# A change to a kernel

A Trainium2 kernel in Tile. Each change is traced through the code before it is run; then its result is given, and at the end why.

## The inputs

From the reference program:

~~~python
D_MODEL = 1024
BATCH = 1
SEQ = 1024
DEPTH = 1
CHUNK = 64
EPS = 1e-6
D_MIX = D_MODEL
D_A = D_MIX // 2
A_HEADS = 4
A_HEAD_DIM = D_A // A_HEADS
GMLP_BLOCK = 128
D_B = D_MIX - D_A
B_HEADS = 4
B_KEY_DIM = D_B // B_HEADS
B_VAL_DIM = D_B // B_HEADS
D_BK = B_HEADS * B_KEY_DIM
D_BV = B_HEADS * B_VAL_DIM
D_IN = 2 * D_A + 2 * D_BK + 2 * D_BV
N_GROUPS = 4
EXPERTS_PER_GROUP = 8
N_EXPERTS = N_GROUPS * EXPERTS_PER_GROUP
TOP_K_IN_GROUP = 2
D_EXPERT = D_MODEL // 2
MOE_BLOCK = 256
kernel_name = "hybrid_gmlp_hgrn2_hiermoe_block"
_drawn_inputs = setup_inputs
def setup_inputs(seed: int = 0) -> dict:
    key = jax.random.key(seed)
    ks = jax.random.split(key, 20)
    nrm = jax.random.normal
    f32 = jnp.float32
    d = D_MODEL
    return {
        "x": nrm(ks[0], (BATCH, SEQ, d), f32),
        "norm1_gain": 1.0 + 0.05 * nrm(ks[1], (DEPTH, d), f32),
        "w_in": nrm(ks[2], (DEPTH, d, D_IN), f32) * d ** -0.5,
        "gmlp_v_gain": 1.0 + 0.05 * nrm(ks[3], (DEPTH, D_A), f32),
        "gmlp_w_s": nrm(ks[4], (DEPTH, A_HEADS, GMLP_BLOCK, GMLP_BLOCK), f32) * 0.5 * GMLP_BLOCK ** -0.5,
        "gmlp_b_s": 1.0 + 0.1 * nrm(ks[5], (DEPTH, A_HEADS, GMLP_BLOCK), f32),
        "hgrn_lower_bounds": 0.1 * nrm(ks[6], (DEPTH + 1, D_BK), f32),
        "hgrn_out_gain": 1.0 + 0.05 * nrm(ks[7], (DEPTH, D_BV), f32),
        "w_out": nrm(ks[8], (DEPTH, D_MIX, d), f32) * D_MIX ** -0.5,
        "norm2_gain": 1.0 + 0.05 * nrm(ks[9], (DEPTH, d), f32),
        "w_group_router": nrm(ks[10], (DEPTH, d, N_GROUPS), f32) * d ** -0.5,
        "b_group_router": 0.01 * nrm(ks[11], (DEPTH, N_GROUPS), f32),
        "w_expert_router": nrm(ks[12], (DEPTH, d, N_EXPERTS), f32) * d ** -0.5,
        "b_expert_router": 0.01 * nrm(ks[13], (DEPTH, N_EXPERTS), f32),
        "w_gate": nrm(ks[14], (DEPTH, N_EXPERTS, d, D_EXPERT), f32) * d ** -0.5,
        "w_up": nrm(ks[15], (DEPTH, N_EXPERTS, d, D_EXPERT), f32) * d ** -0.5,
        "w_down": nrm(ks[16], (DEPTH, N_EXPERTS, D_EXPERT, d), f32) * D_EXPERT ** -0.5,
        "final_gain": 1.0 + 0.05 * nrm(ks[17], (d,), f32),
    }
def setup_inputs(seed=0):
    import zlib
    import numpy as np
    out = dict(_drawn_inputs(seed))
    spreads = {}
    factors = {'gmlp_v_gain': 3.264,
     'hgrn_lower_bounds': 4.891,
     'b_group_router': 8.0,
     'b_expert_router': 3.679}
    for name, (base, spread) in spreads.items():
        noise = np.random.default_rng([zlib.crc32(name.encode()), seed]).standard_normal(out[name].shape)
        drawn = base * np.exp(spread * noise) if base else spread * noise
        out[name] = __import__('jax').numpy.asarray(drawn.astype(out[name].dtype))
    for name, factor in factors.items():
        out[name] = (out[name] * factor).astype(out[name].dtype)
    return out
~~~

## The kernel

This version passes the check below. Parts that the changes do not touch are left out, as marked.

~~~python
from contextlib import ExitStack
import concourse.bass as bass
import concourse.tile as tile
from concourse import mybir
from concourse.bass import ds
from concourse._compat import with_exitstack
F32 = mybir.dt.float32
F32R = mybir.dt.float32r
BF16 = mybir.dt.bfloat16
I32 = mybir.dt.int32
AF = mybir.ActivationFunctionType
OP = mybir.AluOpType
AX = mybir.AxisListType
PSUM = bass.MemoryType.PSUM
DRAM = bass.MemoryType.DRAM
P = 128
S = 1024
D = 1024
KT = D // P
NT = S // P
DIN = 3072
CH = 64
H = 4
NE = 32
NG = 4
EPG = 8
FE = 512
SLOTS = 128
CAP = S + SLOTS
MAXOV = 2 * S // SLOTS + NE
NONE = 4096
FIXED = 3
BOUNDS = (14, 6, 5)
STEP0 = 96
LATE = 4
NRAW = 10
ORDER = (4, 9, 0, 1, 5, 6, 2, 3, 7, 8)
NXG = 6
AHEAD = 3
EPS = 1e-6
def rows(ap, first, n):
    return ap[first:first + n, :]
@with_exitstack
def body(ctx, tc, x, norm1_gain, w_in, v_gain, w_s, b_s, lower, out_gain, w_out, norm2_gain,
         w_gr, b_gr, w_er, b_er, w_gate, w_up, w_down, final_gain, out):
    nc = tc.nc
    V, A, T, G = nc.vector, nc.scalar, nc.tensor, nc.gpsimd
    x2, out2 = x[0], out[0]
    w_in2, w_out2 = w_in[0], w_out[0]
    wg3, wu3, wd3 = w_gate[0], w_up[0], w_down[0]
    def bc(src, n):
        return bass.AP(tensor=src.tensor, offset=src.offset, ap=[[0, P], [1, n]])
    dram = ctx.enter_context(tc.tile_pool(name="dram", bufs=1, space=DRAM))
    n2_d = dram.tile([S, D], F32, name="n2_d")
    tab_d = dram.tile([NE * CAP, 4], I32, name="tab_d")
    h_d = dram.tile([S, D], F32, name="h_d")
    consts = ctx.enter_context(tc.tile_pool(name="consts", bufs=1, side="left"))
    def const(shape, dt, name):
        return consts.tile(shape, dt, name=name)
    ident = const([P, P], F32, "ident")
    V.memset(ident, 1.0)
    G.affine_select(ident, ident, pattern=[[1, P]], compare_op=OP.is_equal, fill=0.0, base=0, channel_multiplier=-1)
    upto = const([P, P], I32, "upto")
    V.memset(upto, 1)
    G.affine_select(upto, upto, pattern=[[1, P]], compare_op=OP.is_ge, fill=0, base=0, channel_multiplier=-1)
    before_f = const([P, P], F32, "before_f")
    V.memset(before_f, 1.0)
    G.affine_select(before_f, before_f, pattern=[[1, P]], compare_op=OP.is_gt, fill=0.0, base=0, channel_multiplier=-1)
    before = const([P, P], BF16, "before")
# ... lines 70 to 73 left out
    V.memset(ones_f, 1.0)
    eps = const([P, 1], F32, "eps")
    V.memset(eps, EPS)
    down8 = const([P, EPG], F32, "down8")
    G.iota(down8, pattern=[[-1, EPG]], base=EPG, channel_multiplier=0, allow_small_or_imprecise_dtypes=True)
    base_row = const([P, NE], F32, "base_row")
    G.iota(base_row, pattern=[[CAP, NE]], base=0, channel_multiplier=0, allow_small_or_imprecise_dtypes=True)
    vg = const([P, 512], F32, "vg")
    og = const([P, 512], F32, "og")
# ... lines 83 to 85 left out
    def load_consts():
        nc.gpsimd.dma_start(vg, bc(v_gain, 512))
        nc.gpsimd.dma_start(og, bc(out_gain, 512))
        nc.gpsimd.dma_start(bs.rearrange("p a b -> p (a b)"), bc(b_s, 512))
        nc.gpsimd.dma_start(wr[:, :, 0:NG], w_gr[0].rearrange("(k p) c -> p k c", p=P))
        nc.gpsimd.dma_start(wr[:, :, NG:], w_er[0].rearrange("(k p) c -> p k c", p=P))
        nc.gpsimd.dma_start(rb[:, 0:NG], bc(b_gr, NG))
        nc.gpsimd.dma_start(rb[:, NG:], bc(b_er, NE))
    pay = const([P, NT, 2, 4], I32, "pay")
    G.iota(pay[:, :, :, 0], pattern=[[P, NT], [0, 2]], base=0, channel_multiplier=1)
    V.memset(pay[:, :, :, 1], 0)
    V.memset(pay[:, :, :, 3], 0)
    psum = ExitStack()
    ps = psum.enter_context(tc.tile_pool(name="ps", bufs=1, space=PSUM))
    def bank(tag, bufs=1, dt=F32):
        return ps.tile([P, 512], dt, name=tag, tag=tag, bufs=bufs)
    wstack = ExitStack()
    wpool = wstack.enter_context(tc.tile_pool(name="wpool", bufs=9, side="left"))
    mhi, mlo = {}, {}
    def mix_tiles(ks, **how):
        for half in range(2):
            pool = wstack.enter_context(tc.tile_pool(name=f"mix{ks[0]}{half}", bufs=1, side="left", **how))
            for k in ks:
                mhi[k, half] = pool.tile([P, 512], F32R, name=f"mhi{k}{half}")
                mlo[k, half] = pool.tile([P, 512], F32R, name=f"mlo{k}{half}")
    mix_tiles(range(H, 2 * H))
    hpa = wstack.enter_context(tc.tile_pool(name="hpa", bufs=1, side="left"))
    n1stack = ExitStack()
    n1pool = n1stack.enter_context(tc.tile_pool(name="n1pool", bufs=1, side="right"))
    nh = n1pool.tile([P, KT, S], F32R, name="nh")
    nl = n1pool.tile([P, KT, S], F32R, name="nl")
    hst = ExitStack()
    hp = hst.enter_context(tc.tile_pool(name="hp", bufs=1, side="left"))
    def split(hi, lo, raw, gain=None):
        if gain is None:
            A.copy(hi, raw)
            V.tensor_tensor(lo, raw, hi.bitcast(F32), op=OP.subtract)
        else:
            A.mul(hi, raw, gain)
            V.scalar_tensor_tensor(lo, raw, gain, hi.bitcast(F32), op0=OP.mult, op1=OP.subtract)
    def load_part(tiles, src, part, gains, ks=range(KT)):
        for k in ks:
            r = wpool.tile([P, 256], F32, name="wraw", bufs=6)
            nc.sync.dma_start(r, src(k))
            hi = wpool.tile([P, 256], F32R, name="whi" + part)
            lo = wpool.tile([P, 256], F32R, name="wlo" + part)
            split(hi, lo, r, lt[:, k:k + 1] if gains else None)
            tiles.append((hi, lo))
    def cols(w, width, c0, gap=256, n=1):
        def f(k):
            return bass.AP(tensor=w.tensor, offset=w.offset + k * P * width + c0,
                           ap=[[width, P]] + ([[gap, n]] if n > 1 else []) + [[1, 256 // n]])
        return f
    srcs = [dict(T=cols(w_in2, DIN, 1024 + h * P, 512, 2), N=cols(w_in2, DIN, 2048 + h * P, 512, 2)) for h in range(H)]
    srcs += [dict(T=cols(w_in2, DIN, p * 256), N=cols(w_in2, DIN, 512 + p * 256)) for p in range(2)]
    srcs += [dict(T=cols(w_out2, D, 0), N=cols(w_out2, D, 256))]
    chunks = [dict() for _ in srcs]
    def load(c, part, **how):
        if c < len(srcs):
            load_part(chunks[c].setdefault(part, []), srcs[c][part], part, c < H + 2, **how)
    def rstd(ss, n, pool, name, w):
        r = pool.tile([P, w], F32, name=name)
        A.activation(r, ss, AF.Sqrt, bias=eps, scale=1.0 / n)
        V.reciprocal(r, r)
        return r
    xts, n1s = {}, {}
    def norm_front(t):
        sq = hp.tile([P, D], F32, name="n1", tag=("ki", "b")[t % 2])
        ss = hp.tile([P, 1], F32, name="ss", bufs=2)
        A.activation(sq, xts[t], AF.Square, accum_out=ss)
        r = rstd(ss, D, hp, "rs", 1)
        V.tensor_scalar(sq, xts[t], r, None, op0=OP.mult)
        n1s[t] = sq
        x_load(t + 3)
    def norm_back(t):
        for half in range(2):
            pt = bank("tp", 2).rearrange("p (a b) -> p a b", a=4)
            for k in range(4):
                T.transpose(pt[:, k, :], n1s[t][:, (4 * half + k) * P:(4 * half + k + 1) * P], ident)
            hi = nh[:, 4 * half:4 * half + 4, t * P:(t + 1) * P]
            split(hi, nl[:, 4 * half:4 * half + 4, t * P:(t + 1) * P], pt)
    def mm3(acc, k, n, lh, ll, rh, rl):
        T.matmul(acc, lh, rh, start=k == 0, stop=False)
        T.matmul(acc, lh, rl, start=False, stop=False)
        T.matmul(acc, ll, rh, start=False, stop=k == n - 1)
    def proj_t(chunk, b):
        accs = [bank("acc", 4) for _ in range(2)]
        for k in range(KT):
            hi, lo = chunk["T"][k]
            cs = slice(b * P, b * P + P)
            for half in range(2):
                ts = slice(512 * half, 512 * half + 512)
                mm3(accs[half], k, KT, hi[:, cs], lo[:, cs], nh[:, k, ts], nl[:, k, ts])
        return accs
    def proj_n(chunk, t, between=None):
        acc = bank("acc", 4)[:, :256]
        for k in range(KT):
            hi, lo = chunk["N"][k]
            ts = slice(P * t, P * t + P)
            mm3(acc, k, KT, nh[:, k, ts], nl[:, k, ts], hi, lo)
            if between and k == KT // 2 - 1:
                between()
        return acc
    nats = {}
    def naturals(h):
        nats[h] = hp.tile([P, NT, 2, P], F32, name="nat")
        for t in range(NT):
            acc = proj_n(chunks[h], t)
            A.copy(nats[h][:, t], acc)
    man0 = ExitStack()
    man0.enter_context(tc.manual_schedule())
    def x_load(t):
        if t < NT:
            xts[t] = hp.tile([P, D], F32, name="xt", tag=("qe", "ke", "gs")[t % 3])
            (nc.sync if t == 0 else nc.gpsimd).dma_start(xts[t], rows(x2, t * P, P))
    x_load(0)
    l8 = hp.tile([24, P], F32, name="l8", tag="ko")
    nc.sync.dma_start(l8[0:8], norm1_gain[0].rearrange("(k p) -> k p", p=P))
    nc.sync.dma_start(l8[8:16], norm2_gain[0].rearrange("(k p) -> k p", p=P))
    nc.sync.dma_start(l8[16:24], lower.rearrange("l (h p) -> (l h) p", p=P))
    lp = bank("tp", 2)
    T.transpose(lp[:, :24], l8, ident[:24, :24])
# ... lines 208 to 212 left out
    A.activation(hp.tile([P, 1], F32, name="warm"), eps, AF.Sqrt)
# ... lines 214 to 219 left out
    nats[0] = hp.tile([P, NT, 2, P], F32, name="nat")
    for t in range(NT):
        acc = proj_n(chunks[0], t, (lambda: norm_back(t + 1)) if t + 1 < NT else None)
        if t + 2 < NT:
            norm_front(t + 2)
        load(0, "T", ks=[t])
        A.copy(nats[0][:, t], acc)
    load_consts()
    man0.close()
    load(1, "N")
    fill = hp.tile([P, 288], I32, name="fill", tag="tot")
    V.memset(fill, NONE)
    n = NE * CAP * 4 // (P * 288)
    for i in range(n):
        nc.gpsimd.dma_start(tab_d.rearrange("(i p r) c -> i p (r c)", p=P, i=n)[i], fill)
    V.tensor_tensor(wr, wr, g2c[:, :, None].to_broadcast([P, KT, NG + NE]), op=OP.mult)
    lm = hp.tile([P, H], F32, name="lm")
    V.tensor_tensor(lm, lbr[:, 0], lbr[:, 1], op=OP.max)
# ... lines 238 to 240 left out
    V.tensor_tensor(lm, lbr[:, 0], lbr[:, 1], op=OP.add)
    V.reciprocal(lm, lm)
    lb = hp.tile([P, H], F32, name="lb")
    V.tensor_tensor(lb, lbr[:, 0], lm, op=OP.mult)
    lb1 = hp.tile([P, H], F32, name="lb1")
    V.tensor_scalar(lb1, lb, -1.0, 1.0, op0=OP.mult, op1=OP.add)
    wst = const([P, H, P], F32, "wst")
    ws_n = hp.tile([P, H, P], F32, name="ws_n", tag="kn", bufs=2)
    nc.gpsimd.dma_start(ws_n, w_s[0].rearrange("g i j -> i g j"))
    wsp = bank("tp", 2).rearrange("p (a b) -> p a b", a=H)
    for g in range(H):
# ... lines 252 to 256 left out
    for i in range(2):
        s_t = hp.tile([P, 4, P], F32, name=f"sc{i}")
        V.memset(s_t, 0.0)
        sc.append(s_t)
    def head(h, natural_first):
        chunk = chunks[h]
        kk = hpa.tile([P, S], F32, name="kk")
        q = hpa.tile([P, S], F32, name="q")
        accs = proj_t(chunk, 1)
        for half in range(2):
            A.activation(kk[:, 512 * half:512 * half + 512], accs[half], AF.Sigmoid)
        accs = proj_t(chunk, 0)
        for half in range(2):
# ... lines 270 to 277 left out
        b = hp.tile([P, S], F32, name="b")
# ... lines 279 to 284 left out
        tot = hp.tile([P, S // 8], F32, name="tot")
# ... lines 286 to 295 left out
        ke = hp.tile([P, S], F32, name="ke")
        V.tensor_tensor(ke.rearrange("p (c i) -> p c i", i=CH), bc64,
                        bc64[:, :, CH // 2 - 1:CH // 2].to_broadcast([P, S // CH, CH]), op=OP.subtract)
        qe = hp.tile([P, S], F32, name="qe")
        A.activation(qe, ke, AF.Exp)
        V.tensor_tensor(qe, q, qe, op=OP.mult)
        A.activation(ke, ke, AF.Exp, scale=-1.0)
        V.tensor_tensor(ke, kk, ke, op=OP.mult)
        qo = hp.tile([P, NT, CH], F32, name="qo")
        A.activation(qo, b2[:, :, 1], AF.Exp)
        V.tensor_tensor(qo, qo, q2[:, :, 1], op=OP.mult)
        ko = hp.tile([P, NT, CH], F32, name="ko")
# ... lines 308 to 312 left out
        ki = hp.tile([P, S], F32, name="ki")
# ... lines 314 to 316 left out
        V.tensor_tensor(ki, kk, ki, op=OP.mult)
        A.activation(b, b, AF.Exp)
        dec = hp.tile([P, NT], F32, name="dec")
        V.tensor_copy(dec, bt[:, :, P - 1])
        V.tensor_tensor(b, q, b, op=OP.mult)
        gs = hp.tile([P, NT, P], F32, name="gs")
# ... lines 323 to 325 left out
        on = hp.tile([P, NT, P], F32, name="on")
        state = None
        for half in range(2):
            kn = hp.tile([P, 4, P], F32, name="kn", bufs=2)
# ... lines 330 to 343 left out
            for j in range(2):
                ou = bank("ou").rearrange("p (a b) -> p a b", a=4)
                for i in range(2 * j, 2 * j + 2):
# ... lines 347 to 355 left out
                    new = hp.tile([P, P], F32, name="state", bufs=2)
# ... lines 357 to 363 left out
        sq = hp.tile([P, NT, P], F32, name="sq", tag="qe")
        A.activation(sq, on, AF.Square)
        ss = hp.tile([P, NT], F32, name="ss8")
        V.tensor_reduce(ss, sq, axis=AX.X, op=OP.add)
# ... lines 368 to 370 left out
        for half in range(2):
# ... lines 372 to 380 left out
    gp = gst.enter_context(tc.tile_pool(name="gp", bufs=1, side="left", reuse_waits="tile"))
    for p in range(2):
        chunk = chunks[H + p]
        gvs = []
        for half in range(2):
            gvt = hpa.tile([P, 4, 2, P], F32, name="gv", tag=("kk", "q")[half])
            gvs.append(gvt)
        ss = consts.tile([P, NT * 2], F32, name="ssv")
        for t in range(NT):
# ... lines 390 to 392 left out
            for g in range(2):
                s_ = consts.tile([P, P], F32, name="scr", bufs=2)
# ... lines 395 to 404 left out
        ms = {}
        for half in range(2):
            for g in range(2):
# ... lines 408 to 411 left out
                m = gp.tile([P, 4, P], F32, name="m", bufs=4)
                V.tensor_tensor(m, mp, bs[:, None, gg, :].to_broadcast([P, 4, P]), op=OP.add)
                ms[half, g] = m
        for g in range(2):
            gg = 2 * p + g
            accs = proj_t(chunk, g)
            for half in range(2):
                u = gp.tile([P, 512], F32, name="u", bufs=2)
# ... lines 420 to 426 left out
    c2p = c2st.enter_context(tc.tile_pool(name="c2p", bufs=1, side="right", reuse_waits="tile"))
    rst = ExitStack()
    rp = rst.enter_context(tc.tile_pool(name="rp", bufs=1, side="right", reuse_waits="tile"))
    g2 = rp.tile([P, D], F32, name="g2")
    nc.scalar.dma_start(g2, bc(norm2_gain, D))
    korder = [4, 5, 6, 7, 0, 1, 2, 3]
    asum = rp.tile([P, NE], BF16, name="asum", bufs=2)
    V.memset(asum, 0.0)
    scatters = []
    spacer = rp.tile([1, 1], F32, name="spacer")
    def oproj_mm(t, c, part, acc):
        ts = slice(P * (t % 4), P * (t % 4) + P)
        for j in range(4 * part, 4 * part + 4):
            k = korder[j]
            mh, ml = mhi[k, t // 4][:, ts], mlo[k, t // 4][:, ts]
            if c == 1:
                mm3(acc, j, KT, mh, ml, *wo1[k])
            else:
                mm3(acc, j, KT, mh, ml, *chunks[6]["N"][k])
    def oproj_t(t, acc):
        ts = slice(P * (t % 4), P * (t % 4) + P)
        for j, k in enumerate(korder):
            mm3(acc, j, KT, mhi[k, t // 4][:, ts], mlo[k, t // 4][:, ts], *chunks[6]["T"][k])
    def small(w, name, dt=F32):
        return rp.tile([P, w], dt, name=name, bufs=2)
    def first_max(vals, n, name):
        mx = small(1, name + "m")
        V.tensor_reduce(mx, vals, axis=AX.X, op=OP.max)
        oh = small(n, name + "o")
        V.scalar_tensor_tensor(oh, vals, mx, down8[:, 0:n], op0=OP.is_equal, op1=OP.mult)
        m2 = small(1, name + "n")
        V.tensor_reduce(m2, oh, axis=AX.X, op=OP.max)
        V.tensor_scalar(oh, oh, m2, None, op0=OP.is_equal)
        return mx, oh
    def route_logits(t, ht, hT, r):
        lg = bank("sp")[:, :NG + NE]
        for k in range(KT):
            T.matmul(lg, hT[:, k], wr[:, k], start=k == 0, stop=k == KT - 1)
        L = small(NG + NE, "L")
        V.scalar_tensor_tensor(L, lg, r, rb, op0=OP.mult, op1=OP.add)
        gl = L[:, 0:NG]
        gm, goh = first_max(gl, NG, "g")
        sel = rp.tile([P, NG, EPG], F32, name="sel", bufs=2)
        gob = goh[:, :, None].to_broadcast([P, NG, EPG])
        V.tensor_tensor(sel, L[:, NG:].rearrange("p (g e) -> p g e", g=NG), gob, op=OP.mult)
        el = small(EPG, "el")
        V.tensor_reduce(el, sel.rearrange("p g e -> p e g"), axis=AX.X, op=OP.add)
        m1, o1 = first_max(el, EPG, "a")
        el2 = small(EPG, "el2")
        V.scalar_tensor_tensor(el2, o1, -3.0e38, el, op0=OP.mult, op1=OP.add)
        m2, o2 = first_max(el2, EPG, "b")
        ex = small(NG + 1, "ex")
        V.tensor_scalar(ex[:, 0:NG], gl, gm, None, op0=OP.subtract)
        V.tensor_tensor(ex[:, NG:NG + 1], m2, m1, op=OP.subtract)
        A.activation(ex, ex, AF.Exp)
        A.activation(small(1, "warm"), eps, AF.Sqrt)
        oh = []
        for i, o in enumerate((o1, o2)):
            full = rp.tile([P, NG, EPG], F32, name=f"full{i}", bufs=2)
            V.tensor_tensor(full, gob, o[:, None, :].to_broadcast([P, NG, EPG]), op=OP.mult)
            oh.append(full.rearrange("p g e -> p (g e)"))
        at = small(NE, "at", BF16)
        V.tensor_tensor(at, oh[0], oh[1], op=OP.add)
        return ex, oh, at
    def route_rank(t, asum, ex, oh, at):
        rk = bank("ou")[:, :NE]
        T.matmul(rk, before, at, start=True, stop=False)
        T.matmul(rk, ones, asum, start=False, stop=True)
        new = rp.tile([P, NE], BF16, name="asum", bufs=2)
        V.tensor_tensor(new, asum, at, op=OP.add)
        w = small(4, "w")
        V.tensor_reduce(w[:, 0:1], ex[:, 0:NG], axis=AX.X, op=OP.add)
        V.tensor_scalar(w[:, 1:2], ex[:, NG:NG + 1], 1.0, None, op0=OP.add)
        V.reciprocal(w[:, 0:2], w[:, 0:2])
        pf = pay.bitcast(F32)
        V.tensor_tensor(pf[:, t, 0, 2:3], w[:, 0:1], w[:, 1:2], op=OP.mult)
        V.tensor_tensor(pf[:, t, 1, 2:3], pf[:, t, 0, 2:3], ex[:, NG:NG + 1], op=OP.mult)
        row = small(NE, "row")
        V.tensor_tensor(row, rk, base_row, op=OP.add)
        for i in range(2):
            scr = small(NE, "scr2")
            rf = small(1, f"rf{i}")
            V.scalar_tensor_tensor(scr, oh[i], 1.0, row, op0=OP.mult, op1=OP.mult, accum_out=rf)
            ri = small(1, f"ri{i}", I32)
            V.tensor_copy(ri, rf)
            G.memset(spacer, 0.0)
            st = nc.gpsimd.indirect_dma_start(
                out=tab_d[:, :], out_offset=bass.IndirectOffsetOnAxis(ap=ri[:, :1], axis=0),
                in_=pay[:, t, i, :], in_offset=None)
            for other in scatters:
                tc.declare_no_dep(st.ins, other.ins, reason="every row is written once")
            scatters.append(st)
        return new
    man = ExitStack()
    man.enter_context(tc.manual_schedule())
    wo1 = []
    for k in range(0, KT, 2):
        r = rp.tile([P, 2, 512], F32, name="woraw", tag=("hT", "n2")[k // 2 % 2], bufs=2)
        nc.sync.dma_start(r, w_out2[k * P:(k + 2) * P, 512:1024].rearrange("(k p) c -> p k c", p=P))
        for i in range(2):
            hi = c2p.tile([P, 512], F32R, name="wohi", bufs=8)
            lo = c2p.tile([P, 512], F32R, name="wolo", bufs=8)
            split(hi, lo, r[:, i])
            wo1.append((hi, lo))
    def tile_h(t):
        ht = rp.tile([P, D], F32, name="ht", bufs=4)
        nc.scalar.dma_start(ht, rows(x2, t * P, P))
        return ht
    def stats(t, ht):
        n2 = rp.tile([P, D], F32, name="n2", bufs=2)
        ss = rp.tile([P, 1], F32, name="ssr", bufs=2)
        A.activation(n2, ht, AF.Square, accum_out=ss)
        r = rstd(ss, D, rp, "rsr", 1)
        V.scalar_tensor_tensor(n2, ht, r, g2, op0=OP.mult, op1=OP.mult)
        nc.gpsimd.dma_start(rows(n2_d, t * P, P), n2)
        nc.gpsimd.dma_start(rows(h_d, t * P, P), ht)
        return r
    def transposes(t, ht, hT, half):
        pt = bank("tp", 2).rearrange("p (a b) -> p a b", a=4)
        for k in range(4):
            T.transpose(pt[:, k, :], ht[:, (4 * half + k) * P:(4 * half + k + 1) * P], ident)
        A.copy(hT[:, 4 * half:4 * half + 4], pt)
    hts = {0: tile_h(0), 1: tile_h(1)}
    hT, rr = {}, {}
    for t in range(NT + 1):
# ... lines 552 to 567 left out
        if t < NT:
            acc1 = bank("acc", 4)
            oproj_mm(t, 1, 0, acc1)
            hT[t] = rp.tile([P, KT, P], F32, name="hT", bufs=2)
# ... lines 572 to 577 left out
    cols_t = rp.tile([P, D], F32, name="cols_t", tag="n2", bufs=2)
    used = [0]
    def col(w, name, dt=F32):
        c = cols_t[:NE, used[0]:used[0] + w]
        used[0] += w
        return c if dt == F32 else c.bitcast(dt)
    cp = bank("sp")
    T.matmul(cp[:NE, 0:NE], ones[:, 0:NE], asum, start=True, stop=True)
    T.matmul(cp[:NE, 64:65], asum, ones[:, 0:1], start=True, stop=True)
    ecol = col(1, "ecol")
    erow = col(NE, "erow")
    jj = col(MAXOV, "jj")
    key, keyr, frow, fcol = col(1, "key"), col(NE, "keyr"), col(NE, "frow"), col(1, "fcol")
    G.iota(ecol, pattern=[[0, 1]], base=0, channel_multiplier=1, allow_small_or_imprecise_dtypes=True)
    G.iota(erow, pattern=[[1, NE]], base=0, channel_multiplier=0, allow_small_or_imprecise_dtypes=True)
    G.iota(jj, pattern=[[1, MAXOV]], base=0, channel_multiplier=0, allow_small_or_imprecise_dtypes=True)
    for src, f in ((ecol, fcol), (erow, frow)):
        V.tensor_scalar(f, src, float(FIXED), 65536.0, op0=OP.is_lt, op1=OP.mult)
        V.tensor_tensor(f, f, src, op=OP.subtract)
    V.scalar_tensor_tensor(key, cp[:NE, 64:65], 32.0, fcol, op0=OP.mult, op1=OP.add)
    V.scalar_tensor_tensor(keyr, cp[:NE, 0:NE], 32.0, frow, op0=OP.mult, op1=OP.add)
# ... lines 599 to 604 left out
    V.tensor_tensor(keyr, keyr, fxr, op=OP.add)
    pos = col(1, "pos")
    gt = col(NE, "gt")
    V.tensor_scalar(gt, keyr, key, None, op0=OP.is_gt)
    V.tensor_reduce(pos, gt, axis=AX.X, op=OP.add)
    poh = col(NE, "poh")
    V.tensor_scalar(poh, erow, pos, None, op0=OP.is_equal)
    op_ = bank("ou")
    T.matmul(op_[:1, 0:NE], ecol, poh, start=True, stop=True)
    ordi = const([1, NE], I32, "ordi")
    V.tensor_copy(ordi, op_[:1, 0:NE])
    cap = col(1, "cap")
    c2 = col(1, "c2")
    V.tensor_scalar(cap, pos, float(FIXED), STEP0 - 64.0 - 32.0 * len(BOUNDS), op0=OP.is_lt, op1=OP.mult)
    for bound in BOUNDS:
        V.tensor_scalar(c2, pos, float(bound), 32.0, op0=OP.is_lt, op1=OP.mult)
        V.tensor_tensor(cap, cap, c2, op=OP.add)
    V.tensor_scalar(cap, cap, 64.0, None, op0=OP.add)
    nbi = col(1, "nbi", I32)
    nb = col(1, "nb")
    V.tensor_tensor(nb, cp[:NE, 64:65], cap, op=OP.subtract)
    V.tensor_scalar(nbi, nb, float(SLOTS - 1), 0.0, op0=OP.add, op1=OP.max)
    V.tensor_single_scalar(nbi, nbi, 7, op=OP.arith_shift_right)
    V.tensor_copy(nb, nbi)
    pp = bank("ou")
    T.matmul(pp[:NE, 0:1], before_f[:NE, :NE], nb, start=True, stop=True)
    lo = col(2, "lo")
    V.tensor_copy(lo[:, 0:1], pp[:NE, 0:1])
    V.tensor_tensor(lo[:, 1:2], lo[:, 0:1], nb, op=OP.add)
    ind = col(MAXOV, "ind")
    tm = col(MAXOV, "tm")
    V.tensor_scalar(ind, jj, lo[:, 0:1], None, op0=OP.is_ge)
    V.tensor_scalar(tm, jj, lo[:, 1:2], None, op0=OP.is_lt)
    V.tensor_tensor(ind, ind, tm, op=OP.mult)
    V.tensor_scalar(tm, jj, lo[:, 0:1], float(SLOTS), op0=OP.subtract, op1=OP.mult)
    er = col(1, "er")
    V.scalar_tensor_tensor(er, ecol, float(CAP), cap, op0=OP.mult, op1=OP.add)
    V.scalar_tensor_tensor(tm, tm, er, ind, op0=OP.add, op1=OP.mult)
    ovp = bank("ou")
    T.matmul(ovp[:1, 0:MAXOV], ecol, ind, start=True, stop=True)
    T.matmul(ovp[:1, 64:64 + MAXOV], ones_f[:NE], tm, start=True, stop=True)
    T.matmul(ovp[:1, 128:129], ones_f[:NE], nb, start=True, stop=True)
    ovi = const([1, 129], I32, "ovi")
    V.memset(ovi, 0)
    V.tensor_copy(ovi[:, 0:MAXOV], ovp[:1, 0:MAXOV])
    V.tensor_copy(ovi[:, 64:64 + MAXOV], ovp[:1, 64:64 + MAXOV])
    V.tensor_copy(ovi[:, 128:129], ovp[:1, 128:129])
    rst.close()
    c2st.close()
    wstack.close()
    psum.close()
    est = ExitStack()
    ea = est.enter_context(tc.tile_pool(name="ea", bufs=1, side="left", reuse_waits="tile"))
    ring = [est.enter_context(tc.tile_pool(name=f"ring{i}", bufs=1, side="left", reuse_waits="tile"))
            for i in range(NRAW)]
    xp = est.enter_context(tc.tile_pool(name="xp", bufs=1, side="right", reuse_waits="tile"))
    ep = est.enter_context(tc.tile_pool(name="ep", bufs=1, side="right", reuse_waits="tile"))
    ps2 = est.enter_context(tc.tile_pool(name="ps2", bufs=1, space=PSUM, reuse_waits="tile"))
    xgs = []
    for i in range(NXG):
        xt = xp.tile([P, D], F32, name=f"xg{i}")
        xgs.append(xt)
    nblk = [0]
    nraw = [0]
    SP, POOL = mybir.EngineType.SP, mybir.EngineType.Pool
    def acc2():
        return ps2.tile([P, 512], F32, name="acc2", bufs=6)
    def tp2():
        return ps2.tile([P, 4, P], F32, name="tp2", bufs=2)
    def slots(st, row, m):
        sl = ep.tile([P, 4], I32, name="sl", bufs=12)
        nc.gpsimd.dma_start(sl[:m], tab_d[row, :])
        st["sl"].append((sl, m))
    def gather(st):
        for sl, m in st["sl"]:
            xg = xgs[nblk[0] % NXG]
            if nblk[0] < NXG:
                G.memset(xg, 0.0)
            nblk[0] += 1
            nc.gpsimd.indirect_dma_start(
                out=xg[:m], out_offset=None, in_=n2_d[:, :],
                in_offset=bass.IndirectOffsetOnAxis(ap=sl[:m, 0:1], axis=0), bounds_check=S - 1, oob_is_err=False)
            st["xg"].append(xg)
    def xT(st):
        for (sl, m), xg in zip(st["sl"], st["xg"]):
            xh = ep.tile([P, KT, P], F32R, name="xh", bufs=3)
            xl = ep.tile([P, KT, P], F32R, name="xl", bufs=3)
            xv = xg.rearrange("p (c k) -> p k c", k=KT)
            for half in range(2):
                pt = tp2()
                for k in range(4):
                    T.transpose(pt[:, k, :m], xv[:m, 4 * half + k, :], ident[:m, :m])
                hs = slice(4 * half, 4 * half + 4)
                split(xh[:, hs, :m], xl[:, hs, :m], pt[:, :, :m])
            st["x"].append((xh, xl))
    def hT_(st):
        for (sl, m), hh in zip(st["sl"], st["h"]):
            hv = hh.rearrange("p (c k) -> p k c", k=4)
            pt = tp2()
            for k in range(4):
                T.transpose(pt[:, k, :m], hv[:m, k, :], ident[:m, :m])
            hhi = ea.tile([P, 4, P], F32R, name="hhi", bufs=3)
            hlo = ep.tile([P, 4, P], F32R, name="hlo", bufs=3)
            split(hhi[:, :, :m], hlo[:, :, :m], pt[:, :, :m])
            st["hT"].append((hhi, hlo))
    def w_ap(w, e, k):
        src = w[e] if isinstance(e, int) else w[ds(e, 1)].rearrange("o r c -> (o r) c")
        return src.rearrange("(p k) c -> p (k c)", k=k)
    def raw(st, which, half):
        w, k = ((wg3, 8), (wu3, 8), (wd3, 4))[which]
        i = ORDER[nraw[0] % NRAW]
        nraw[0] += 1
        r = ring[i].tile([P, 2048], F32, name=f"eraw{i}")
        nc.sync.dma_start(r, w_ap(w, st["e"], k)[:, 2048 * half:2048 * half + 2048])
        return r
    def esplit(r, c):
        hi = ea.tile([P, 1024], F32R, name="ehi", bufs=4)
        lo = ea.tile([P, 1024], F32R, name="elo", bufs=4)
        split(hi, lo, r[:, 1024 * c:1024 * c + 1024])
        return hi, lo
    def unit_mm(st, which, q, hi, lo):
        if q == 0:
            n = 2 if which == 2 else 1
            st["acc"][which] = [[acc2() for _ in range(n)] for _ in st["sl"]]
        for b, (sl, m) in enumerate(st["sl"]):
            acc = st["acc"][which][b]
            if which < 2:
                xh, xl = st["x"][b]
                for k in range(2):
                    kk = 2 * q + k
                    fs = slice(k * FE, (k + 1) * FE)
                    mm3(acc[0][:m], kk, KT, xh[:, kk, :m], xl[:, kk, :m], hi[:, fs], lo[:, fs])
            else:
                hhi, hlo = st["hT"][b]
                for c in range(2):
                    cs = slice(c * 512, c * 512 + 512)
                    mm3(acc[c][:m], q, 4, hhi[:, q, :m], hlo[:, q, :m], hi[:, cs], lo[:, cs])
    def unit_post(st, which, q):
        if q < 3:
            return
        for b, (sl, m) in enumerate(st["sl"]):
            acc = st["acc"][which][b]
            if which == 0:
                hh = ea.tile([P, FE], F32, name="hh", bufs=2)
                A.activation(hh[:m], acc[0][:m], AF.Silu)
                st["h"].append(hh)
            elif which == 1:
                hh = st["h"][b]
                V.tensor_tensor(hh[:m], acc[0][:m], hh[:m], op=OP.mult)
            else:
                y = ep.tile([P, D], F32, name="y", bufs=3)
                wt = sl.bitcast(F32)[:m, 2:3]
                for c in range(2):
                    A.mul(y[:m, c * 512:(c + 1) * 512], acc[c][:m], wt)
                nc.gpsimd.indirect_dma_start(
                    out=h_d[:, :], out_offset=bass.IndirectOffsetOnAxis(ap=sl[:m, 0:1], axis=0),
                    in_=y[:m], in_offset=None, bounds_check=S - 1, oob_is_err=False, compute_op=OP.add)
    def new_step(e):
        return dict(e=e, sl=[], xg=[], x=[], h=[], hT=[], acc={})
    def blocks(n):
        c = STEP0 if n < FIXED else 64 + 32 * sum(n < bound for bound in BOUNDS)
        return [(o, min(SLOTS, c - o)) for o in range(0, c, SLOTS)]
    places = list(range(NE))
    places.insert(18, places.pop(FIXED + 1))
    places.insert(10, places.pop(FIXED))
    steps = [(n, blocks(n)) for n in places]
    sts = {}
    def start_step(s_):
        n, blocks = steps[s_]
        if s_ < FIXED:
            e, base = s_, s_ * CAP
        else:
            e = nc.values_load(ordi[:, n:n + 1], engines=[SP, POOL], min_val=0, max_val=NE - 1)
            base = e * CAP
        st = sts[s_] = new_step(e)
        for o, m in blocks:
            slots(st, slice(base + o, base + o + m) if s_ < FIXED else ds(base + o, m), m)
    units = []
    for s_ in range(NE + 1):
        if s_ < NE:
            units += [("G", s_, 0, q) for q in range(2)]
        if s_ > 0:
            units += [("hT", s_ - 1)]
        if s_ < NE:
            units += [("G", s_, 0, q) for q in range(2, 4)]
        if s_ > 0:
            units += [("D", s_ - 1, 2, q) for q in range(4)]
        if s_ + 1 < NE:
            units += [("xT", s_ + 1)]
        if s_ < NE:
            units += [("U", s_, 1, q) for q in range(4)]
    wunits = [u for u in units if len(u) == 4]
    raws, splits = {}, {}
    LOADS, SPLITS = 2 * NRAW, 3
    started, gathered = [0], [0]
    def prepare(s_):
        while started[0] <= min(s_ + 1, NE - 1):
            start_step(started[0])
            started[0] += 1
        while gathered[0] <= min(s_, NE - 1):
            gather(sts[gathered[0]])
            gathered[0] += 1
    def ensure(i, ahead_split):
        for j in range(i, min(i + LOADS, len(wunits))):
            _, s_, which, q = wunits[j]
            if j not in raws:
                while started[0] <= s_:
                    start_step(started[0])
                    started[0] += 1
                if q % 2 == 0:
                    raws[j] = raw(sts[s_], which, q // 2)
                else:
                    raws[j] = raws[j - 1]
        for j in range(i, min(i + SPLITS + 1, len(wunits))):
            if j not in splits:
                splits[j] = esplit(raws[j], wunits[j][3] % 2)
    ensure(0, 0)
    prepare(AHEAD - 1)
    xT(sts[0])
    i = 0
    for u in units:
        if u[0] == "hT":
            hT_(sts[u[1]])
        elif u[0] == "xT":
            xT(sts[u[1]])
        else:
            ensure(i, 0)
            _, s_, which, q = u
            if which == 0 and q == 0:
                prepare(s_ + AHEAD)
            unit_mm(sts[s_], which, q, *splits[i])
            unit_post(sts[s_], which, q)
            i += 1
    man.close()
    n_ov = nc.values_load(ovi[:, 128:129], min_val=0, max_val=MAXOV)
    with tc.For_i(0, n_ov, 1) as j:
        e = nc.values_load(ovi[:, ds(j, 1)], engines=[SP], min_val=0, max_val=NE - 1)
        r0 = nc.values_load(ovi[:, ds(j + 64, 1)], engines=[POOL], min_val=0, max_val=NE * CAP - SLOTS)
        st = new_step(e)
        slots(st, ds(r0, SLOTS), SLOTS)
        nblk[0] = 0
        gather(st)
        xT(st)
        for which in range(3):
            if which == 2:
                hT_(st)
            for q in range(4):
                if q % 2 == 0:
                    r = raw(st, which, q // 2)
                unit_mm(st, which, q, *esplit(r, q % 2))
                unit_post(st, which, q)
    est.close()
    fst = ExitStack()
    fp = fst.enter_context(tc.tile_pool(name="fp", bufs=4, side="left"))
    fg = fp.tile([P, D], F32, name="fg", bufs=1)
    nc.scalar.dma_start(fg, bc(final_gain, D))
    for t in range(NT):
        yt = fp.tile([P, D], F32, name="yt")
        nc.sync.dma_start(yt, rows(h_d, t * P, P))
        ss = fp.tile([P, 1], F32, name="fss")
        ot = fp.tile([P, D], F32, name="ot")
        A.activation(ot, yt, AF.Square, accum_out=ss)
        r = rstd(ss, D, fp, "frs", 1)
        V.scalar_tensor_tensor(ot, yt, r, fg, op0=OP.mult, op1=OP.mult)
        nc.scalar.dma_start(rows(out2, t * P, P), ot)
    fst.close()
_INS = ["x", "norm1_gain", "w_in", "gmlp_v_gain", "gmlp_w_s", "gmlp_b_s", "hgrn_lower_bounds", "hgrn_out_gain",
        "w_out", "norm2_gain", "w_group_router", "b_group_router", "w_expert_router", "b_expert_router",
        "w_gate", "w_up", "w_down", "final_gain"]
_OUTS = [((1, 1024, 1024), "float32")]
def kernel(**inputs):
    import numpy as _np
    import concourse.bacc as _bacc
    import concourse.tile as _tile
    from concourse import mybir as _mybir
    from concourse.bass_utils import run_bass_kernel_spmd as _run
    nc = _bacc.Bacc("TRN2", target_bir_lowering=False, num_devices=1)
    arrays, args = {}, []
    for name in _INS:
        a = _np.ascontiguousarray(inputs[name])
        arrays[f"in_{name}_dram"] = a
        args.append(nc.dram_tensor(f"in_{name}_dram", a.shape, _mybir.dt.from_np(a.dtype), kind="ExternalInput").ap())
    for i, (shape, dtype) in enumerate(_OUTS):
        dt = _mybir.dt.from_np(_np.dtype(dtype))
        args.append(nc.dram_tensor(f"out_{i}_dram", shape, dt, kind="ExternalOutput").ap())
    with _tile.TileContext(nc) as tc:
        body(tc, *args)
    r = _run(nc, [arrays], core_ids=[0])
    return r.results[0]["out_0_dram"]
~~~

## The check

Each version is built for the chip and then run in the instruction-level simulator with its race detector on. The run must end, and the outputs must be finite and agree with the reference within bounds. A version can fail by a data race, a semaphore race, a deadlock, NaN or inf, wrong values, a read of memory that it has not written, or a refusal by the build. The simulator fills memory that was never written with NaN and refuses most reads of bytes that still belong to an earlier tile. Tile gives a tile its slot at its first write; tiles of one tag take their slots in the order in which the code first writes them, while other ready work may be reordered; a deadlock over slots is found when the kernel is built.

## Change 1, to the kernel above

~~~diff
--- before.py
+++ after.py
@@ -38,6 +38,7 @@
 NXG = 6
 AHEAD = 3
 EPS = 1e-6
+RSQRT = 1597463007.0
 def rows(ap, first, n):
     return ap[first:first + n, :]
 @with_exitstack
@@ -675,16 +676,21 @@
         sl = ep.tile([P, 4], I32, name="sl", bufs=12)
         nc.gpsimd.dma_start(sl[:m], tab_d[row, :])
         st["sl"].append((sl, m))
+    def next_xg():
+        xg = xgs[nblk[0] % NXG]
+        if nblk[0] < NXG:
+            G.memset(xg, 0.0)
+        nblk[0] += 1
+        return xg
+    def gather_rows(src, sl, m):
+        xg = next_xg()
+        nc.gpsimd.indirect_dma_start(
+            out=xg[:m], out_offset=None, in_=src[:, :],
+            in_offset=bass.IndirectOffsetOnAxis(ap=sl[:m, 0:1], axis=0), bounds_check=S - 1, oob_is_err=False)
+        return xg
     def gather(st):
         for sl, m in st["sl"]:
-            xg = xgs[nblk[0] % NXG]
-            if nblk[0] < NXG:
-                G.memset(xg, 0.0)
-            nblk[0] += 1
-            nc.gpsimd.indirect_dma_start(
-                out=xg[:m], out_offset=None, in_=n2_d[:, :],
-                in_offset=bass.IndirectOffsetOnAxis(ap=sl[:m, 0:1], axis=0), bounds_check=S - 1, oob_is_err=False)
-            st["xg"].append(xg)
+            st["xg"].append(gather_rows(n2_d, sl, m))
     def xT(st):
         for (sl, m), xg in zip(st["sl"], st["xg"]):
             xh = ep.tile([P, KT, P], F32R, name="xh", bufs=3)
@@ -710,13 +716,15 @@
     def w_ap(w, e, k):
         src = w[e] if isinstance(e, int) else w[ds(e, 1)].rearrange("o r c -> (o r) c")
         return src.rearrange("(p k) c -> p (k c)", k=k)
-    def raw(st, which, half):
-        w, k = ((wg3, 8), (wu3, 8), (wd3, 4))[which]
+    def raw(src):
         i = ORDER[nraw[0] % NRAW]
         nraw[0] += 1
         r = ring[i].tile([P, 2048], F32, name=f"eraw{i}")
-        nc.sync.dma_start(r, w_ap(w, st["e"], k)[:, 2048 * half:2048 * half + 2048])
+        nc.sync.dma_start(r, src)
         return r
+    def w_raw(st, which, half):
+        w, k = ((wg3, 8), (wu3, 8), (wd3, 4))[which]
+        return raw(w_ap(w, st["e"], k)[:, 2048 * half:2048 * half + 2048])
     def esplit(r, c):
         hi = ea.tile([P, 1024], F32R, name="ehi", bufs=4)
         lo = ea.tile([P, 1024], F32R, name="elo", bufs=4)
@@ -739,7 +747,11 @@
                 for c in range(2):
                     cs = slice(c * 512, c * 512 + 512)
                     mm3(acc[c][:m], q, 4, hhi[:, q, :m], hlo[:, q, :m], hi[:, cs], lo[:, cs])
-    def unit_post(st, which, q):
+    def scatter(dst, sl, m, y, **how):
+        nc.gpsimd.indirect_dma_start(
+            out=dst[:, :], out_offset=bass.IndirectOffsetOnAxis(ap=sl[:m, 0:1], axis=0),
+            in_=y[:m], in_offset=None, bounds_check=S - 1, oob_is_err=False, **how)
+    def unit_post(st, which, q, last=False):
         if q < 3:
             return
         for b, (sl, m) in enumerate(st["sl"]):
@@ -756,9 +768,10 @@
                 wt = sl.bitcast(F32)[:m, 2:3]
                 for c in range(2):
                     A.mul(y[:m, c * 512:(c + 1) * 512], acc[c][:m], wt)
-                nc.gpsimd.indirect_dma_start(
-                    out=h_d[:, :], out_offset=bass.IndirectOffsetOnAxis(ap=sl[:m, 0:1], axis=0),
-                    in_=y[:m], in_offset=None, bounds_check=S - 1, oob_is_err=False, compute_op=OP.add)
+                if last:
+                    st["y"] = y
+                    continue
+                scatter(h_d, sl, m, y, compute_op=OP.add)
     def new_step(e):
         return dict(e=e, sl=[], xg=[], x=[], h=[], hT=[], acc={})
     def blocks(n):
@@ -779,6 +792,50 @@
         st = sts[s_] = new_step(e)
         for o, m in blocks:
             slots(st, slice(base + o, base + o + m) if s_ < FIXED else ds(base + o, m), m)
+    fin = {}
+    def rsqrt(ms, w, m=P):
+        y = ep.tile([P, w], F32, name="rsq", bufs=2)[:m]
+        a = ep.tile([P, w], F32, name="rsqa", bufs=2)[:m]
+        V.tensor_scalar(ms, ms, EPS, None, op0=OP.add)
+        V.tensor_single_scalar(a.bitcast(I32), ms.bitcast(I32), 1, op=OP.arith_shift_right)
+        V.tensor_scalar(y.bitcast(I32), a.bitcast(I32), -1.0, RSQRT, op0=OP.mult, op1=OP.add)
+        for _ in range(3):
+            V.tensor_tensor(a, y, y, op=OP.mult)
+            V.scalar_tensor_tensor(a, a, -0.5, ms, op0=OP.mult, op1=OP.mult)
+            V.scalar_tensor_tensor(y, a, 1.5, y, op0=OP.add, op1=OP.mult)
+        return y
+    def square(z, ms, m=P):
+        A.activation(fin["scr"][:m], z, AF.Square, scale=D ** -0.5, accum_out=ms)
+    def h_rows(ap, i):
+        return ap[256 * i:256 * i + 256].rearrange("(p c) d -> p (c d)", c=2)
+    def fin_start():
+        fin["fg"], fin["scr"] = next_xg(), next_xg()
+        nc.gpsimd.dma_start(fin["fg"], bc(final_gain, D))
+        fin["ms"] = ep.tile([P, NT], F32, name="fms")
+    def fin_pass(i, r):
+        for c in range(2):
+            square(r[:, c * D:(c + 1) * D], fin["ms"][:, 2 * i + c:2 * i + c + 1])
+        rs = rsqrt(fin["ms"][:, 2 * i:2 * i + 2], 2)
+        for c in range(2):
+            z = r[:, c * D:(c + 1) * D]
+            V.scalar_tensor_tensor(z, z, rs[:, c:c + 1], fin["fg"], op0=OP.mult, op1=OP.mult)
+        nc.sync.dma_start(h_rows(out2, i), r)
+    def fix_load(st):
+        (sl, m), = st["sl"]
+        st["hr"] = gather_rows(h_d, sl, m)
+    def fix(st, newton=True):
+        (sl, m), = st["sl"]
+        z = st["hr"][:m]
+        ms = ep.tile([P, 1], F32, name="xms", bufs=2)[:m]
+        square(z, ms, m)
+        if newton:
+            r = rsqrt(ms, 1, m)
+        else:
+            r = ep.tile([P, 1], F32, name="xr")[:m]
+            A.activation(r, ms, AF.Sqrt, bias=eps[:m])
+            V.reciprocal(r, r)
+        V.scalar_tensor_tensor(z, z, r, fin["fg"][:m], op0=OP.mult, op1=OP.mult)
+        scatter(out2, sl, m, z)
     units = []
     for s_ in range(NE + 1):
         if s_ < NE:
@@ -789,13 +846,17 @@
             units += [("G", s_, 0, q) for q in range(2, 4)]
         if s_ > 0:
             units += [("D", s_ - 1, 2, q) for q in range(4)]
+            if s_ - 1 == NE - LATE + 1:
+                units += [("F", q) for q in range(4)]
         if s_ + 1 < NE:
             units += [("xT", s_ + 1)]
         if s_ < NE:
             units += [("U", s_, 1, q) for q in range(4)]
-    wunits = [u for u in units if len(u) == 4]
+    wunits = [u for u in units if u[0] in "GUD"]
+    loads = [u for u in units if u[0] == "F" or u[0] in "GUD" and u[3] % 2 == 0]
+    loaded = [0]
     raws, splits = {}, {}
-    LOADS, SPLITS = 2 * NRAW, 3
+    SPLITS = 3
     started, gathered = [0], [0]
     def prepare(s_):
         while started[0] <= min(s_ + 1, NE - 1):
@@ -804,21 +865,27 @@
         while gathered[0] <= min(s_, NE - 1):
             gather(sts[gathered[0]])
             gathered[0] += 1
-    def ensure(i, ahead_split):
-        for j in range(i, min(i + LOADS, len(wunits))):
-            _, s_, which, q = wunits[j]
-            if j not in raws:
+    def load_ahead(u):
+        n = min(loads.index(u) + NRAW, len(loads))
+        while loaded[0] < n:
+            l = loads[loaded[0]]
+            loaded[0] += 1
+            if l[0] == "F":
+                raws[l] = raw(h_rows(h_d, l[1]))
+            else:
+                _, s_, which, q = l
                 while started[0] <= s_:
                     start_step(started[0])
                     started[0] += 1
-                if q % 2 == 0:
-                    raws[j] = raw(sts[s_], which, q // 2)
-                else:
-                    raws[j] = raws[j - 1]
-        for j in range(i, min(i + SPLITS + 1, len(wunits))):
-            if j not in splits:
-                splits[j] = esplit(raws[j], wunits[j][3] % 2)
-    ensure(0, 0)
+                raws[l] = w_raw(sts[s_], which, q // 2)
+    def ensure(i):
+        u = wunits[i]
+        if u[3] % 2 == 0:
+            load_ahead(u)
+        for v in wunits[i:i + SPLITS + 1]:
+            if v not in splits:
+                splits[v] = esplit(raws[v[:3] + (v[3] // 2 * 2,)], v[3] % 2)
+    ensure(0)
     prepare(AHEAD - 1)
     xT(sts[0])
     i = 0
@@ -827,14 +894,30 @@
             hT_(sts[u[1]])
         elif u[0] == "xT":
             xT(sts[u[1]])
+        elif u[0] == "F":
+            fin_pass(u[1], raws[u])
         else:
-            ensure(i, 0)
+            ensure(i)
             _, s_, which, q = u
             if which == 0 and q == 0:
                 prepare(s_ + AHEAD)
-            unit_mm(sts[s_], which, q, *splits[i])
-            unit_post(sts[s_], which, q)
+            unit_mm(sts[s_], which, q, *splits[u])
+            unit_post(sts[s_], which, q, s_ == NE - 1)
             i += 1
+            if (which, q) == (2, 3):
+                if s_ == NE - LATE - 1:
+                    fin_start()
+                elif NE - LATE <= s_ < NE - 1:
+                    fix_load(sts[s_])
+                if s_ == NE - 2:
+                    sts[NE - 1]["hr"] = gather_rows(h_d, *sts[NE - 1]["sl"][0])
+            if s_ == NE - 1 and which == 1 and q:
+                fix(sts[NE - 1 - LATE + q])
+    st = sts[NE - 1]
+    (sl, m), = st["sl"]
+    V.tensor_tensor(st["hr"][:m], st["hr"][:m], st["y"][:m], op=OP.add)
+    fix(st, False)
+    scatter(h_d, sl, m, st["y"], compute_op=OP.add)
     man.close()
     n_ov = nc.values_load(ovi[:, 128:129], min_val=0, max_val=MAXOV)
     with tc.For_i(0, n_ov, 1) as j:
@@ -850,24 +933,12 @@
                 hT_(st)
             for q in range(4):
                 if q % 2 == 0:
-                    r = raw(st, which, q // 2)
+                    r = w_raw(st, which, q // 2)
                 unit_mm(st, which, q, *esplit(r, q % 2))
                 unit_post(st, which, q)
+        fix_load(st)
+        fix(st)
     est.close()
-    fst = ExitStack()
-    fp = fst.enter_context(tc.tile_pool(name="fp", bufs=4, side="left"))
-    fg = fp.tile([P, D], F32, name="fg", bufs=1)
-    nc.scalar.dma_start(fg, bc(final_gain, D))
-    for t in range(NT):
-        yt = fp.tile([P, D], F32, name="yt")
-        nc.sync.dma_start(yt, rows(h_d, t * P, P))
-        ss = fp.tile([P, 1], F32, name="fss")
-        ot = fp.tile([P, D], F32, name="ot")
-        A.activation(ot, yt, AF.Square, accum_out=ss)
-        r = rstd(ss, D, fp, "frs", 1)
-        V.scalar_tensor_tensor(ot, yt, r, fg, op0=OP.mult, op1=OP.mult)
-        nc.scalar.dma_start(rows(out2, t * P, P), ot)
-    fst.close()
 _INS = ["x", "norm1_gain", "w_in", "gmlp_v_gain", "gmlp_w_s", "gmlp_b_s", "hgrn_lower_bounds", "hgrn_out_gain",
         "w_out", "norm2_gain", "w_group_router", "b_group_router", "w_expert_router", "b_expert_router",
         "w_gate", "w_up", "w_down", "final_gain"]
~~~

### Trace

1. Hunks in order.
 - `RSQRT = 1597463007.0`: a constant.
 - `next_xg`, `gather_rows`: the old `gather` body is factored; same `xgs` ring and `nblk` counter.
 - `raw(src)`, `w_raw`: the ring load takes any source.
 - `scatter`, `unit_post(..., last)`: the last step keeps `y` in `st["y"]`.
 - New helpers `rsqrt`, `square`, `h_rows`, `fin_start`, `fin_pass`, `fix_load`, `fix`; new `ep` tags `rsq`, `rsqa`, `fms`, `xms`, `xr`.
 - Units: four `("F", q)` after D of step 29; `wunits` and `loads` are filtered by letter.
 - `load_ahead`/`ensure`: lookahead of 10 loads, dictionary keys are now unit tuples.
 - Main loop: calls to `fin_start`, `fix_load`, `fix`, then a tail for step 31.
 - Overflow loop: `fix_load(st)`, `fix(st)` at the end. The final pass with pool `fp` is removed.

2. Unit filters. `u[0] in "GUD"` is a substring test: "hT", "xT" and "F" are not substrings, so `u[3]` is read only on 4-tuples. `splits[v]` reads `raws[v[:3] + (v[3] // 2 * 2,)]`, which is the tuple of the even unit and therefore the key written by `raws[l]`. It closes.

3. Load order. Each `s_` has loads G0, G2, D(s-1)0, D(s-1)2, U0, U2. Let F0 have index f. Backwards: f-1 D(29)2, f-2 D(29)0, f-3 G(30)2, f-4 G(30)0, f-5 U(29)2, f-6 U(29)0, f-7 D(28)2, f-8 D(28)0, f-9 G(29)2. `n = loads.index(u) + NRAW` loads up to index(u)+9, so F0 is issued at G(29)2, F1 at D(28)0, F2 at D(28)2, F3 at U(29)0. Could F0 miss the scatter of step 27? D(27,3) lies in iteration `s_`=28, ahead of U(28) and G(29). All four loads are written after every accumulate of steps 0 to 27. `h_d` is a Tile DRAM tile, so the read after the write is ordered by a semaphore.

4. Ring slots. First trip: `ensure(0)` issues 10 loads into 10 rings. A load at index j+9 reuses the slot of j-1; at the even unit of j both halves of a weight load j-1 are already split (three units ahead). Around F: at D(29)2, loads reach f+8. D(29)q3 splits U(30)q2, which needs index f+5: present. At U(30)0 (f+4) loads reach f+13, whose slot is F3's (f+3). F3's last reader is `nc.sync.dma_start(h_rows(out2, i), r)`, and the F units stand before `xT` and U(30). Every wait on a slot therefore points backwards in written order, even under `manual_schedule`. At the end `min(..., len(loads))` bounds it.

5. SP now holds a store that waits for V. Does V wait for something behind it on SP? `fin_pass` needs only the F loads, `fg` and `scr`, all issued earlier. The new `D(28)` scatter waits for F0 to F2 reads, also issued earlier. No cycle.

6. Ring of `xgs`. Blocks: n=0..2 give 96 (one), n=3,4 give 160 (two each), n=5 gives 128, the rest one: 34 blocks. `prepare(31)` at G(28,0) issues all gathers, so `nblk`=34 at `fin_start`, after D(27,3). `fg` takes xgs[34%6=4], `scr` xgs[5], which held steps 26 and 27 (block indices 28, 29), both already transposed. Step 28 has index 30 and xgs[0], 29 xgs[1], 30 xgs[2], 31 xgs[3]. The `hr` gathers take 36..39, so xgs[0], 1, 2, 3. Is xgs[3] still needed when the last is written? `xT(31)` runs in iteration 30; that gather follows D(30,3) in iteration 31. In the overflow loop `nblk[0] = 0` gives xgs[0] to the gather and xgs[1] to `fix_load`, each with a memset; `fg` and `scr` at 4 and 5 stay intact. It closes.

7. Which rows are right? A token untouched by steps 28..31 and by overflow is final in `fin_pass`. A token of step 28, 29 or 30 is regathered after that step's accumulate and rewritten by `fix(sts[27 + q])` for q=1,2,3 during U(31), which follows D(30). With two such experts the later fix has both sums and writes second. For step 31, `hr` is gathered after the scatter of step 30, then `y` (already times `wt`) is added, and `fix(st, False)` writes. `h_d` then gets `y`, before the loop, so overflow fixes read complete rows. The removed final pass has no other reader.

8. Single-block unpack `(sl, m), = st["sl"]`: positions 28..31 give c=64, one block; overflow has one. `sl` has 12 buffers; step 28's is block 30 of 34, so nothing reallocates it before its fix.

9. Padding. Slots hold 4096, over S-1, so gather and scatter skip them. The stale `xg` rows are old finite activations, or zeros in the loop, where mean + EPS = 1e-6. No NaN: `z`, `hr` and `y` are written on all of `[:m]`.

10. `rsqrt`. `ms` is sum(z²)/D because `scale=D ** -0.5` precedes Square. The shift is raw int32. `a * -1 + RSQRT` is done in fp32: the Trainium skill says integers are exact only below 2^24, so about 1e9 is rounded by up to about 64 per operation. As float bits that is about 1e-5 relative in a guess that is already 3% off. Newton: a=y², a=-0.5·a·ms, y=(a+1.5)y; three steps take 3e-2 to about 2e-3, 5e-6, then fp32 level. The result is below 2^31, so the cast is safe. The non-Newton form uses `bias=eps[:m]` on the mean without prior EPS, correctly once.

11. Same-engine chains on V, such as `y` after `a`, need semaphores by the Trainium skill's vector page; all are Tile tiles, so Tile places them. Two-input operands all start at partition 0, so the quadrant hazard is absent.

12. `out2` writes: `h_rows(out2, i)` covers rows 256i+2p+c, four times, 1024 rows in all, and loads and stores use one mapping. The scatters from Pool then overwrite rows. Is store before scatter ordered? They run on different queues, and the skill says only a completion semaphore orders DMAs. `out2` is a kernel argument, not a pool tile. Tile is stated to track write-after-write and to remove the synchronisation burden, but its history is described in terms of tiles. The accesses are written in the right order on one tensor; this rests on Tile treating it like `h_d`. Indices within one scatter are unique, since an expert holds a token once.

13. Space. ring 81920, `xp` 24576, `ep` 12288+12288+6144+12288+384=43392, `ea` 6144+16384+16384+4096=43008: 192896 bytes. Visible and inferred constants come to about 14400, giving about 207300 against about 212,800. New tags, padded to 32 bytes: 32+64+64+64+32=256. It fits; `fp` is gone.

14. Allocation order of new tags: `xms` and `rsq` with 2 buffers are consumed within each call. `rsq` has widths 2 and 1 under one tag, sized to the larger. `y` has 3 buffers and only the last is held. No slot cycle.

15. Weighing. No wrong value, stale slot or space fault was found. The riskiest new access is `scatter(out2, sl, m, z)` after `nc.sync.dma_start(h_rows(out2, i), r)`, ordered only if Tile tracks the output tensor; the F units standing before U(31) give it the right order to enforce. The other delicate one, the early F load, is closed by `n = min(loads.index(u) + NRAW, len(loads))` with LATE=4. The forecast is a pass, with a DRAM race as the main alternative.

Verdict before the run: it passes the check (chance of passing: 82 in 100).

### Result

The version passed the check.

## Why change 1 passed

A near version deadlocked:

~~~text
DeadlockException: Deadlock detected!
Tile eraw4_11223 (needed by I-11224, InstDMACopy from kernel.py::724) is waiting for a slot of tag 'eraw4' (without tag= or offset=, a tile's tag is its name) of pool 'ring4' (bufs=1); all of that tag's slots are held by eraw4_11014.
If the tiles on a line above must be live at the same time, raise bufs= for their tag or give some of them another tag.
  line 957, in kernel: with _tile.TileContext(nc) as tc:
~~~

From that version to this one (the hunks that bear on the fault; one other is left out):

~~~diff
--- before.py
+++ after.py
@@ -717,11 +717,13 @@
         src = w[e] if isinstance(e, int) else w[ds(e, 1)].rearrange("o r c -> (o r) c")
         return src.rearrange("(p k) c -> p (k c)", k=k)
-    def raw(st, which, half):
-        w, k = ((wg3, 8), (wu3, 8), (wd3, 4))[which]
+    def raw(src):
         i = ORDER[nraw[0] % NRAW]
         nraw[0] += 1
         r = ring[i].tile([P, 2048], F32, name=f"eraw{i}")
-        nc.sync.dma_start(r, w_ap(w, st["e"], k)[:, 2048 * half:2048 * half + 2048])
+        nc.sync.dma_start(r, src)
         return r
+    def w_raw(st, which, half):
+        w, k = ((wg3, 8), (wu3, 8), (wd3, 4))[which]
+        return raw(w_ap(w, st["e"], k)[:, 2048 * half:2048 * half + 2048])
     def esplit(r, c):
         hi = ea.tile([P, 1024], F32R, name="ehi", bufs=4)
@@ -805,24 +807,18 @@
     def square(z, ms, m=P):
         A.activation(fin["scr"][:m], z, AF.Square, scale=D ** -0.5, accum_out=ms)
-    def fin_load():
+    def h_rows(ap, i):
+        return ap[256 * i:256 * i + 256].rearrange("(p c) d -> p (c d)", c=2)
+    def fin_start():
         fin["fg"], fin["scr"] = next_xg(), next_xg()
-        nc.sync.dma_start(fin["fg"], bc(final_gain, D))
-        fin["h"] = []
-        for i in range(NT // 2):
-            r = ring[ORDER[nraw[0] % NRAW]].tile([P, 2048], F32, name=f"eraw{ORDER[nraw[0] % NRAW]}")
-            nraw[0] += 1
-            nc.sync.dma_start(r, h_d[256 * i:256 * i + 256].rearrange("(p c) d -> p (c d)", c=2))
-            fin["h"].append(r)
+        nc.gpsimd.dma_start(fin["fg"], bc(final_gain, D))
         fin["ms"] = ep.tile([P, NT], F32, name="fms")
-    def fin_square(i):
+    def fin_pass(i, r):
         for c in range(2):
-            square(fin["h"][i][:, c * D:(c + 1) * D], fin["ms"][:, 2 * i + c:2 * i + c + 1])
-        fin["r", i] = rsqrt(fin["ms"][:, 2 * i:2 * i + 2], 2)
-    def fin_out(i):
-        r = fin["h"][i]
+            square(r[:, c * D:(c + 1) * D], fin["ms"][:, 2 * i + c:2 * i + c + 1])
+        rs = rsqrt(fin["ms"][:, 2 * i:2 * i + 2], 2)
         for c in range(2):
             z = r[:, c * D:(c + 1) * D]
-            V.scalar_tensor_tensor(z, z, fin["r", i][:, c:c + 1], fin["fg"], op0=OP.mult, op1=OP.mult)
-        nc.sync.dma_start(out2[256 * i:256 * i + 256].rearrange("(p c) d -> p (c d)", c=2), r)
+            V.scalar_tensor_tensor(z, z, rs[:, c:c + 1], fin["fg"], op0=OP.mult, op1=OP.mult)
+        nc.sync.dma_start(h_rows(out2, i), r)
     def fix_load(st):
         (sl, m), = st["sl"]
@@ -851,11 +847,15 @@
         if s_ > 0:
             units += [("D", s_ - 1, 2, q) for q in range(4)]
+            if s_ - 1 == NE - LATE + 1:
+                units += [("F", q) for q in range(4)]
         if s_ + 1 < NE:
             units += [("xT", s_ + 1)]
         if s_ < NE:
             units += [("U", s_, 1, q) for q in range(4)]
-    wunits = [u for u in units if len(u) == 4]
+    wunits = [u for u in units if u[0] in "GUD"]
+    loads = [u for u in units if u[0] == "F" or u[0] in "GUD" and u[3] % 2 == 0]
+    loaded = [0]
     raws, splits = {}, {}
-    LOADS, SPLITS = 2 * NRAW, 3
+    SPLITS = 3
     started, gathered = [0], [0]
     def prepare(s_):
@@ -866,19 +866,25 @@
             gather(sts[gathered[0]])
             gathered[0] += 1
-    def ensure(i, ahead_split):
-        for j in range(i, min(i + LOADS, len(wunits))):
-            _, s_, which, q = wunits[j]
-            if j not in raws:
+    def load_ahead(u):
+        n = min(loads.index(u) + NRAW, len(loads))
+        while loaded[0] < n:
+            l = loads[loaded[0]]
+            loaded[0] += 1
+            if l[0] == "F":
+                raws[l] = raw(h_rows(h_d, l[1]))
+            else:
+                _, s_, which, q = l
                 while started[0] <= s_:
                     start_step(started[0])
                     started[0] += 1
-                if q % 2 == 0:
-                    raws[j] = raw(sts[s_], which, q // 2)
-                else:
-                    raws[j] = raws[j - 1]
-        for j in range(i, min(i + SPLITS + 1, len(wunits))):
-            if j not in splits:
-                splits[j] = esplit(raws[j], wunits[j][3] % 2)
-    ensure(0, 0)
+                raws[l] = w_raw(sts[s_], which, q // 2)
+    def ensure(i):
+        u = wunits[i]
+        if u[3] % 2 == 0:
+            load_ahead(u)
+        for v in wunits[i:i + SPLITS + 1]:
+            if v not in splits:
+                splits[v] = esplit(raws[v[:3] + (v[3] // 2 * 2,)], v[3] % 2)
+    ensure(0)
     prepare(AHEAD - 1)
     xT(sts[0])
@@ -889,25 +895,23 @@
         elif u[0] == "xT":
             xT(sts[u[1]])
+        elif u[0] == "F":
+            fin_pass(u[1], raws[u])
         else:
-            ensure(i, 0)
+            ensure(i)
             _, s_, which, q = u
             if which == 0 and q == 0:
                 prepare(s_ + AHEAD)
-            unit_mm(sts[s_], which, q, *splits[i])
+            unit_mm(sts[s_], which, q, *splits[u])
             unit_post(sts[s_], which, q, s_ == NE - 1)
             i += 1
             if (which, q) == (2, 3):
                 if s_ == NE - LATE - 1:
-                    fin_load()
+                    fin_start()
                 elif NE - LATE <= s_ < NE - 1:
                     fix_load(sts[s_])
                 if s_ == NE - 2:
                     sts[NE - 1]["hr"] = gather_rows(h_d, *sts[NE - 1]["sl"][0])
-            if s_ == NE - 1 and which == 1:
-                fin_square(q)
-                fin_out(q)
-                if q == 3:
-                    for j in range(NE - LATE, NE - 1):
-                        fix(sts[j])
+            if s_ == NE - 1 and which == 1 and q:
+                fix(sts[NE - 1 - LATE + q])
     st = sts[NE - 1]
     (sl, m), = st["sl"]
~~~

The risk is ring slots. `raw` cycles ten one-buffer pools, so a load must be read out before the tenth load after it is needed.

The near version took four ring tiles in `fin_load`, right after D(27) q3, and first read them in `fin_square` and `fin_out` during U(31). By count, weight loads 0 to 179 were already placed, so the first of the four has `nraw` 180, ring 4. The next ring 4 load has `nraw` 190: weight load 186, D(30) q0. The message fits: line 724 is the weight `nc.sync.dma_start` in the old `raw`, waiting for `eraw4`, "held by eraw4_11014" (likely that first tile). D(30)'s splits stand before `fin_square(0)` on the in-order engines, so the read that would free the slot never comes. This rule comes from the code and message; the build found it.

In the passing version the four F loads sit in `loads` where they are consumed, after D(29) and before U(30). `n = min(loads.index(u) + NRAW, len(loads))` places nothing beyond ten, and `fin_pass` precedes the U(30) q0 call that reuses all four slots. `fg` also moved to the Pool queue; no run isolates that.

On a chip. No chip run of this version is shown, and a pass in the simulator leaves that open.

The trace in hindsight. The forecast was right. Step 4 decided it: F3's slot is reused only from U(30)0, after the F units, and step 3's issue points recount correctly. Step 12 rested on a guess that Tile tracks `out2` like `h_d`; the pass, with the race detector on, settles that for the simulator only. Step 13 rested on an estimate, "Visible and inferred constants come to about 14400", including left-out lines; the pass settles only that everything fits. Step 15 named the `out2` scatter as riskiest, yet the near run shows the ring order was where it broke; step 4 had already closed it.

To carry over. When extra loads join a fixed slot ring under a manual schedule, check that each is read out before a unit whose own load needs the same slot: a tile first read after such a unit, on an in-order engine where the unit's work waits for that load, deadlocks the build.
